# A change to a kernel

A Trainium2 kernel in raw Bass. Each change is traced through the code before it is run; then its result is given, and at the end why.

## The inputs

From the reference program:

~~~python
D_MODEL = 1024
BATCH = 1
SEQ = 256
DEPTH = 2
CHUNK = 64
N_A = DEPTH // 2
N_B = DEPTH - N_A
N_DENSE = (DEPTH + 1) // 2
N_MOE = DEPTH // 2
GMLP_CHUNK = 128
A_FFN = 6 * D_MODEL
A_HALF = A_FFN // 2
A_GROUPS = 8
A_GROUP_DIM = A_HALF // A_GROUPS
B_HEAD_DIM = 64
B_HEADS = D_MODEL // B_HEAD_DIM
Q_BLOCK = 128
D_FF = ((8 * D_MODEL // 3 + 255) // 256) * 256
N_EXPERTS = 8
TOP_K = 2
D_EXPERT = 7 * D_MODEL // 2
RMS_EPS = 1e-6
NEG_INF = -1e30
HEAD_DIM = 64
ROT_DIM = HEAD_DIM // 4
ROPE_THETA = 500000.0
DIL_GROUPS = ((128, 1), (512, 4), (2048, 16))
HEADS_PER_DIL_GROUP = 2
N_HEADS_A = len(DIL_GROUPS) * HEADS_PER_DIL_GROUP
N_HEADS_B = 6
N_HEADS_M = 4
MOBA_BLOCK = 256
MOBA_TOPK = 3
MOBA_Q_CHUNK = 32
N_MEM = 256
D_FF_2 = 4 * D_MODEL
N_BRANCH = 3
WIDTH_A = N_HEADS_A * HEAD_DIM
WIDTH_A_OUT = HEADS_PER_DIL_GROUP * HEAD_DIM
WIDTH_B = N_HEADS_B * HEAD_DIM
WIDTH_M = N_HEADS_M * HEAD_DIM
D_IN = 3 * WIDTH_A + 3 * WIDTH_B + WIDTH_M + N_BRANCH * D_MODEL
def setup_inputs(seed=0):
    out = dict(first_inputs(seed))
    for name, value in second_inputs(seed + 1).items():
        if name != "x":
            out[name + "_2"] = value
    return out
def setup_inputs(seed=0):
    import zlib
    import numpy as np
    out = dict(_drawn_inputs(seed))
    spreads = {}
    factors = {'a_v_norm_g': 3.173,
     'kv_norm_g': 8.0,
     'kv_b_f': 3.658,
     'k_norm_g': 3.925,
     'b_norm_g': 4.478,
     'q_norm_g': 8.0,
     'norm_mix_2': 3.945,
     'norm_mem_2': 8.0}
    for name, (base, spread) in spreads.items():
        noise = np.random.default_rng([zlib.crc32(name.encode()), seed]).standard_normal(out[name].shape)
        drawn = base * np.exp(spread * noise) if base else spread * noise
        out[name] = jnp.asarray(drawn.astype(out[name].dtype))
    for name, factor in factors.items():
        out[name] = (out[name] * factor).astype(out[name].dtype)
    return out
~~~

## The kernel

This version passes the check below. Parts that the changes do not touch are left out, as marked.

~~~python
from contextlib import ExitStack
import concourse.bass as bass
from concourse import mybir
F32 = mybir.dt.float32
F32R = mybir.dt.float32r
BF16 = mybir.dt.bfloat16
I32 = mybir.dt.int32
U32 = mybir.dt.uint32
ALU = mybir.AluOpType
ACT = mybir.ActivationFunctionType
AX = mybir.AxisListType
P = 128
S = 256
NT = S // P
D = 1024
KC = D // P
BANK = 512
EPS = 1e-6
DEPTH = 2
HD = 64
A_HALF = 3072
A_GROUPS = 8
# ... lines 23 to 30 left out
SLOTS = P
# ... lines 32 to 40 left out
UNIT = 2048
RING = 3
AHEAD = RING - 1
E_RAW = 7
C_ID, C_TRI, C_IOTA, C_ONES, C_COS = 0, 128, 256, 384, 640
# ... lines 46 to 48 left out
G_A, G_F, G_KV, G_B, G_BT = 0, 8, 16, 24, 32
G_M = 40
G_K, G_Q, G_BF, G_L = 48, 49, 50, 51
N_SML = G_L + DEPTH * 3 * KC
# ... lines 53 to 81 left out
FIRST, LAYER = unit_numbers()
N_FIRST, N_LAYER = len(FIRST), len(LAYER)
UNITS = {k: n for n, k in enumerate(FIRST)}
UNITS.update({k: N_FIRST + n for n, k in enumerate(LAYER)})
assert N_LAYER % RING == 0
SLOT = [n % RING for n in range(N_FIRST)] + [n % RING for n in range(N_LAYER)]
LANDED = [16 * SLOT[:n + 1].count(s) for n, s in enumerate(SLOT)]
T_FIRST = ([("nA", g) for g in range(4)] + [("wsT", i) for i in range(2)] + [("sp", j) for j in range(2 * A_GROUPS)]
           + [("au", c, b) for c in range(NA) for b in range(2)]
           + [("nF", g) for g in range(4)] + [("fu", c) for c in range(NF)]
           + [("nKV", g) for g in range(4)] + [("nB", g) for g in (2, 3, 0, 1)] + [("fT", 0)]
           + [("kT", g) for g in range(4)] + [("qT", g) for g in range(4)]
           + [("oT", g) for g in (2, 3)] + [("nM", g) for g in range(4)])
T_LAYER = ([("nX", g) for g in range(4)] + [("nMem", g) for g in range(4)]
# ... lines 96 to 102 stand in the diff
    last = [None, None]
    for where, keys in (("first", T_FIRST), ("layer", T_LAYER)):
        if where == "layer":
            last = [None, None]
        for n, k in enumerate(keys):
            bank = k[-1] % 2
            T_NUM[k] = n + (len(T_FIRST) if where == "layer" else 0)
            T_BANK[k] = bank
            T_PREV[k] = last[bank]
            last[bank] = k
number_fills()
H_FIRST = [k for k in T_FIRST if k[0] not in NOT_SPLIT]
H_LAYER = [k for k in T_LAYER if k[0] not in NOT_SPLIT]
H_NUM = {k: n for n, k in enumerate(H_FIRST + H_LAYER)}
N_HL = len(H_LAYER)
PROJ = {k: n for n, k in enumerate([("av", c) for c in range(NA)] + QKVG + [("in", c) for c in range(NQ)] + [("mk", 0)]
# ... lines 119 to 174 left out
def program(nc, x, mem, cst_d, masks_d, sml_d, gv_d, gm_d, gfin_d, a_w_spatial, kv_f, m_w_router, w_first, w_expert,
            w_layer, out):
    ctx = ExitStack()
    with ctx:
        def sb(name, shape, dt=F32):
            return ctx.enter_context(nc.sbuf_tensor(name, shape, dt))
        def sem(name):
            return ctx.enter_context(nc.semaphore(name))
        def two_views(name, shape):
            offset = (nc.sbuf_base + 31) // 32 * 32
            rounded = sb(name + "_r", shape, F32R)
            return nc.alloc_sbuf_tensor_at(name, shape, F32, offset=offset), rounded
        raw = sb("raw", [P, RING, UNIT])
        w_hi = sb("w_hi", [P, RING, UNIT], F32R)
        w_lo = sb("w_lo", [P, RING, UNIT], F32R)
        h = sb("h", [P, NT, D])
        xr, xr_hi = two_views("xr", [P, NT, D])
        x_hi = sb("x_hi", [P, KC, S], F32R)
        x_lo = sb("x_lo", [P, KC, S], F32R)
# ... lines 194 to 199 left out
        kT, kTr = two_views("kT", [P, KC, S])
        cst = sb("cst", [P, N_CST])
        sml = sb("sml", [P, N_SML])
# ... lines 203 to 216 left out
        ident = cst[:, C_ID:C_ID + P]
# ... lines 218 to 227 left out
        wsT = slab(4, A_GROUPS * P, at=D).rearrange("p (g i) -> p g i", g=A_GROUPS)
# ... lines 229 to 270 left out
        T = ctx.enter_context(nc.psum_tensor("T", [P, 2, BANK], F32))
# ... lines 272 to 275 left out
        def pair(n):
            return [U[:, t, :] for t in range(NT)] if n % 2 == 0 else [Y[:, t, :] for t in range(NT)]
# ... lines 278 to 280 left out
        def gathered(e):
# ... lines 282 to 284 left out
            tok = slice(slot * SLOTS, (slot + 1) * SLOTS)
            return x_hi[:, :, tok], x_lo[:, :, tok]
        def gather_bank(m, f):
            if m == 0 and f >= 2:
                return T[:, 3 - f, :]
            return Y[:, 3 - f % 2, :]
        def turned_gather(m, f, half):
            return gather_bank(m, f).rearrange("p (i c) -> p i c", i=2)[:, :, half * SLOTS:(half + 1) * SLOTS]
        def back_steps(e):
            return {3: (0, 1), 4: (2, 3)} if e == 0 else {1: (0, 1), 2: (2, 3)}
        def turn_step(e):
            return 5 if e == 0 else 3
        def gathered_no(m, f, half):
            if m == 0:
                return 8 - f if half else f + 1
            return 8 * m + 2 * f + half + 1
        def expert_tokens_no(e):
            return 4 * (e + 1) if e < 2 else 8 * (e // 2) + 8
        def hid_banks(key):
            return pair(1 if key[1] == 1 else 0)
# ... lines 305 to 316 stand in the diff
        s_gm = sem("s_gm")
        hg_ready = sem("hg_ready")
        s_wf = sem("s_wf")
        s_wr = sem("s_wr")
        xr_rounded = sem("xr_rounded")
        g_step = sem("g_step")
        xr_split = sem("xr_split")
        s_mem = sem("s_mem")
        s_gfin = sem("s_gfin")
        s_zero = sem("s_zero")
        s_bf = sem("s_bf")
        loaded = [sem(f"loaded{i}") for i in range(RING)]
        hi_ready = sem("hi_ready")
        lo_ready = sem("lo_ready")
        unit_used = sem("unit_used")
        t_filled = sem("t_filled")
        t_split = sem("t_split")
        t_done = sem("t_done")
# ... lines 335 to 417 left out
        def used(key, l=None):
            n = UNITS[key] + 1
            return n if l is None else l * N_LAYER + n
        def filled(key, l=None):
            n = T_NUM[key] + 1
            return n if l is None else l * N_TL + n
        def split(key, l=None):
            n = H_NUM[key] + 1
            return n if l is None else l * N_HL + n
        def proj(key, l=None):
            n = PROJ[key] + 1
            return n if l is None else l * N_PL + n
        def hid(key, l=None):
# ... lines 431 to 438 left out
        def norm_no(key, l=None):
            n = NORMS[key] + 1
            return n if l is None else l * 3 + n
        def xr_no(key, l=None):
            n = XRS[key] + 1
            return n if l is None else l * 2 + n
        def rs_no(key, l=None):
# ... lines 446 to 462 left out
        def turned_heads(name, g, half):
            bank = layer_bank(g) if name == "qT2" else T[:, T_BANK[name, g], :]
            return bank[half * HD:(half + 1) * HD, :].rearrange("p (k n) -> p k n", k=2)
        def layer_bank(g):
            return (T[:, 0, :], T[:, 1, :], U[:, 0, :], U[:, 1, :])[g]
        def odd_no(name, g, l=0):
            return {"kT": 0, "qT": 4, "qT2": 8 + 4 * l}[name] + g + 1
        def token_tile(g):
            return g // 2, 4 * (g % 2), slice(g // 2 * P, (g // 2 + 1) * P)
        def late(key, t):
            return rsn[:, LATE[key], t:t + 1]
        def sums_no(key, l=None):
            n = ["ad", "fd", "bo", "wo", "md"].index(key) + 1
            return n if l is None else l * 2 + n
        def item_no(i, l=None):
            return i + 1 if l is None else l * N_I2 + N_I1 + i + 1
        def pj_no(br, t, l):
            return (l * NT + t) * 3 + (0, 2, 1)[br] + 1
        def o0_no(l=None):
            return 2 if l is None else 2 + 2 * l + 2
        def o_no(t, l=None):
# ... lines 484 to 489 stand in the diff
            i = k % E_RAW
# ... lines 491 to 506 stand in the diff
            sp.wait_ge(xr_ready, xr_no("O"))
            sp.sem_inc(e_lo, E_RAW)
            npass = sp.alloc_register("npass")
            with sp.Fori(0, npass) as ps:
                base = sp.snap(ps * N_EU)
                for k in range(N_EU):
                    if k == E_RAW - RING:
                        sp.wait_ge(lo_ready, N_FIRST)
                    sp.wait_ge(e_lo, base + (k + 1))
                    sp.dma_start(e_raw(k), w_expert[k]).then_inc(e_loaded[k % E_RAW], 16)
                sp.wait_ge(r_done, 1)
                sp.reg_load(npass, npass_i[0:1, 0:1])
            passes = sp.value_load(npass_i[0:1, 0:1], min_val=1, max_val=2)
            units = sp.snap(passes * N_EU + (E_RAW - RING + 1))
            for l in range(DEPTH):
                for u in range(N_FIRST, N_FIRST + N_LAYER):
                    if l == 0 and u < N_FIRST + RING:
                        sp.wait_ge(e_lo, units + (u - N_FIRST))
                    if u == N_FIRST + RING:
                        sp.wait_ge(h_done, h_no("X", 1, l))
                        sp.dma_start(memr, mem.rearrange("b (t p) d -> p (b t) d", p=P)).then_inc(s_mem, 16)
                    sp.wait_ge(lo_ready, l * N_LAYER + (u + 1 - RING))
                    sp.dma_start(raw[:, unit_slot(u), :], w_layer[l, u - N_FIRST]).then_inc(loaded[unit_slot(u)], 16)
            sp.wait_ge(xr_ready, xr_no("O") + DEPTH * 2 + 1)
            sp.dma_start(out[0, 0:P, :], xr[:, 0, :]).then_inc(s_out, 16)
            sp.wait_ge(out_ready, 1)
            sp.dma_start(out[0, P:S, 0:BANK], xr[:, 1, 0:BANK]).then_inc(s_out, 16)
            sp.wait_ge(xr_ready, xr_no("O") + DEPTH * 2 + 2)
            sp.dma_start(out[0, P:S, BANK:D], xr[:, 1, BANK:D]).then_inc(s_out, 16)
            sp.wait_ge(s_out, 3 * 16)
        @block.gpsimd
        def _(pool):
            pool.wait_ge(loaded[1], 16)
# ... lines 540 to 542 left out
            pool.dma_start(cst[:, P:N_CST], cst_d[:, P:N_CST]).then_inc(s_rest, 16)
            pool.dma_start(wf, kv_f.rearrange("(kc p) n -> p kc n", p=P)).then_inc(s_wf, 16)
            pool.dma_start(wr, m_w_router[0].rearrange("(kc p) n -> p kc n", p=P)).then_inc(s_wr, 16)
            pool.memset(qz[HD:HD + 1, :, :], 1.0).then_inc(s_zero, 1)
            pool.wait_ge(ncum_ready, 1)
            pool.dma_start(kT[HD:HD + 1, :, :], ncum[0:KC, :]).then_inc(s_ncum, 16)
            pool.dma_start(k_more[HD:HD + 1, :, :], ncum[KC:HEADS, :]).then_inc(s_ncum, 16)
# ... lines 550 to 568 left out
        def _(act):
            at = [0]
            def hi(u, l=None):
                s = unit_slot(u)
                n = LANDED[u]
                act.wait_ge(loaded[s], n if l is None else l * (N_LAYER // RING * 16) + n)
                if u >= RING:
                    n = u + 1 - RING
                    act.wait_ge(unit_used, n if l is None else l * N_LAYER + n)
                act.activation(w_hi[:, s, :], raw[:, s, :], ACT.Copy).then_inc(hi_ready, 1)
# ... lines 579 to 588 left out
            def split_rows(name, dest, gain, l=None, groups=4, start=0):
                for g in range(start, groups):
                    act.wait_ge(t_filled, filled((name, g), l))
                    b = T_BANK[name, g]
                    t, k0, tok = token_tile(g)
                    if gain is None:
                        last = act.activation(dest[:, k0:k0 + 4, tok], T[:, b, :].rearrange("p (k n) -> p k n", k=4), ACT.Copy)
                    else:
                        for i in range(4):
                            last = act.activation(dest[:, k0 + i, tok], T[:, b, i * P:(i + 1) * P], ACT.Copy,
                                                  scale=gain[:, k0 + i:k0 + i + 1])
                    last.then_inc(t_split, 1)
# ... lines 601 to 606 left out
            def gains(c):
                return sml[:, c:c + KC]
            def evac(key, dest, func, banks, norm, l=None):
                ahead((*key, 1), l)
                act.wait_ge(unit_used, used((*key, 1), l))
# ... lines 612 to 614 left out
            def hidden(key, func, norm, l=None, width=BANK):
# ... lines 616 to 619 left out
                act.wait_ge(unit_used, used((*key, 1), l))
# ... lines 621 to 637 left out
            def mlp_unturned(l):
                hidden(("mu", 0), ACT.Relu, "U", l)
                for c in range(1, NU):
# ... lines 641 to 650 left out
                    if c >= 2:
                        ahead(("md", c - 2, 1), l)
                        act.wait_ge(unit_used, used(("md", c - 2, 1), l))
                    for p in range(2):
                        act.wait_ge(m_square, unturned(c, p, l))
                        act.activation(t_hi[:, hidden_columns(c % 2, p), :].rearrange("p k n -> p (k n)"), pr[:, p, :],
                                       ACT.Copy).then_inc(m_hi, 1)
                ahead(("md", NU - 2, 1), l)
            def split_hidden(key, chunks, l=None):
                buf = key[1] % 2
                for b in range(chunks // 2):
                    k = (*key, b) if chunks == 4 else key
                    act.wait_ge(t_filled, filled(k, l))
                    d = t_hi[:, 4 * buf + 2 * b:4 * buf + 2 * b + 2, :]
                    act.activation(d.rearrange("p k n -> p (k n)"), T[:, T_BANK[k], :], ACT.Copy).then_inc(t_split, 1)
            def split_o0(dest, chunks, l=None):
                act.wait_ge(o0_turned, 1 if l is None else l + 2)
                for g in range(2):
                    k = slice(4 * g, min(4 * g + 4, chunks))
                    n = k.stop - k.start
                    act.activation(dest[:, k, 0:P], Y[:, g, 0:n * P].rearrange("p (k n) -> p k n", k=n),
                                   ACT.Copy).then_inc(o0_hi, 1)
            def softmax(items, beside, l=None):
                beside(-1)
                for i in range(-1, len(items)):
# ... lines 676 to 678 left out
                    if i + 1 == len(items):
                        split_o0(*((x_hi, KC) if l is None else (t_hi, 6)), l)
                    if i + 1 == len(items):
                        break
                    t, outs = items[i + 1]
                    act.wait_ge(mx_ready, item_no(i + 1, l))
                    at_col = 0
                    for j, (o, tiles) in enumerate(outs):
                        w = len(tiles) * P
                        last = act.activation(p_sb[:, at_col:at_col + w], logit_bank[:, at_col:at_col + w], ACT.Exp,
                                              bias=nmx[:, (i + 1) % 2, j:j + 1], accum_out=sums[:, t, o:o + 1])
                        at_col += w
                    last.then_inc(p_ready, 1)
# ... lines 692 to 706 stand in the diff
            for c in range(NA):
                evac(("av", c), lambda t: v_a[:, t, c * BANK:(c + 1) * BANK], ACT.Gelu, pair(c), "A")
            root("V", NT)
            def spatial():
                for j in range(1, NT * A_GROUPS, 2):
                    t, g = j // A_GROUPS, j % A_GROUPS
                    act.wait_ge(t_filled, filled(("sp", j)))
                    act.activation(v_a[:, t, g * A_GD:(g + 1) * A_GD], spatial_bank(j), ACT.Identity,
                                   bias=sml[:, G_BT + g:G_BT + g + 1]).then_inc(sp_a, 1)
            act.wait_ge(s_bf, 2)
            mlp("au", "ad", NA, 4, 2, ACT.Gelu, "A", beside=spatial)
            split_moved("nF", x_hi, gains(G_F), ("ad", NA - 1, 0), ("ad", NA - 1, 1), ("fu", 0, 0))
            root("F", NT)
            mlp("fu", "fd", NF, 2, 1, ACT.Silu, "F")
            split_moved("nKV", x_hi, gains(G_KV), ("fd", NF - 2), ("fd", NF - 1), ("kv", 0, 0))
            root("KV", NT)
            split_rows("nB", t_hi, gains(G_B), start=2)
            def evac_part(key, banks):
# ... lines 725 to 739 left out
            def odd_heads(name, dest, g, gain):
                act.wait_ge(t_filled, filled((name, g)))
                act.activation(dest(g, 1), turned_heads(name, g, 1), ACT.Copy, scale=gain[HD:P, :]).then_inc(odd_done, 1)
# ... lines 743 to 758 left out
            def beside1(i):
                if i in (-1, 2):
                    evac_part(*{-1: (QKVG[5], pair(0)), 2: (QKVG[6], side)}[i])
                if i == 4:
                    act.wait_ge(bi_tile0, 1)
                    act.activation(gate_t[:, 0, BANK:2 * BANK], side[0], ACT.Sigmoid,
                                   scale=late("KV", 0)).then_inc(gate_tile0, 1)
# ... lines 766 to 769 left out
            act.wait_ge(unit_used, used(("bi", 3, 1)))
            act.activation(gate_t[:, 1, BANK:2 * BANK], side[1], ACT.Sigmoid, scale=late("KV", 1)).then_inc(proj_out, 1)
# ... lines 772 to 778 left out
            for t in range(NT):
                act.wait_ge(hg_ready, t + 1)
                act.activation(xr_hi[:, t, :], hg[:, t, :], ACT.Copy, scale=late("M", t)).then_inc(xr_rounded, 1)
# ... lines 782 to 786 left out
            act.wait_ge(unit_used, N_FIRST)
            act.sem_inc(e_used, RING)
            def gather_hi(m, f, half, n):
                act.wait_ge(e_gath, n)
                dest = gathered(2 * m + half)[0]
                act.activation(dest[:, 2 * f:2 * f + 2, :], turned_gather(m, f, half), ACT.Copy).then_inc(e_ghi, 1)
# ... lines 793 to 797 left out
            with act.Fori(0, npass) as ps:
# ... lines 799 to 804 left out
                def e_hi_next():
# ... lines 806 to 809 left out
                    act.activation(w_hi[:, s, :], e_raw(k), ACT.Copy).then_inc(e_hi, 1)
# ... lines 811 to 865 left out
            for l in range(DEPTH):
# ... lines 867 to 893 left out
                for g in range(4):
                    act.wait_ge(t_filled, filled(("qT2", g), l))
                    act.activation(qz[HD:P, 4 * g + 1:4 * g + 4:2, :], turned_heads("qT2", g, 1), ACT.Copy,
                                   scale=HD ** -0.5).then_inc(odd_done, 1)
# ... lines 898 to 925 left out
        def _(dve):
# ... lines 927 to 932 left out
            def lo(u, l=None):
                s = unit_slot(u)
                dve.wait_ge(hi_ready, u + 1 if l is None else l * N_LAYER + (u + 1))
                dve.tensor_tensor(w_lo[:, s, :], raw[:, s, :], w_hi[:, s, :].bitcast(F32), ALU.subtract).then_inc(lo_ready, 1)
# ... lines 937 to 965 left out
            def split_rows(name, hi_d, lo_d, gain, l=None, groups=4, start=0):
                for g in range(start, groups):
                    dve.wait_ge(t_split, split((name, g), l))
                    b = T_BANK[name, g]
                    t, k0, tok = token_tile(g)
                    if gain is None:
                        last = dve.tensor_tensor(lo_d[:, k0:k0 + 4, tok], T[:, b, :].rearrange("p (k n) -> p k n", k=4),
                                                 hi_d[:, k0:k0 + 4, tok].bitcast(F32), ALU.subtract)
                    else:
                        for i in range(4):
                            last = dve.scalar_tensor_tensor(lo_d[:, k0 + i, tok], T[:, b, i * P:(i + 1) * P],
                                                            gain[:, k0 + i:k0 + i + 1], hi_d[:, k0 + i, tok].bitcast(F32),
                                                            ALU.mult, ALU.subtract)
                            if name == "nX" and i == 1:
                                last.then_inc(x_half, 1)
                    last.then_inc(t_done, 1)
# ... lines 982 to 988 left out
            def gains(c):
                return sml[:, c:c + KC]
            def gated(key, other, l=None):
                if key != ("au", 0):
                    ahead((*key, 1), l)
                if key[1] > 0:
                    before = (key[0], key[1] - 1)
                    dve.wait_ge(t_filled, filled((*before, 1) if key[0] != "fu" else before, l))
# ... lines 997 to 1015 left out
            def mlp_unturned(l):
# ... lines 1017 to 1021 left out
                for c in range(1, NU):
                    if c == 1:
                        ahead(("mu", 1, 0), l)
                        dve.wait_ge(m_row, l + 1)
                        dve.tensor_copy(rs_row, T[:, 1, 0:S]).then_inc(m_rsb, 1)
# ... lines 1027 to 1030 left out
                    for p in range(2):
                        if p == 0:
                            dve.wait_ge(m_sum, l * (NU - 1) + c)
                        else:
                            dve.wait_ge(unit_used, used(("mu", c, 1), l))
# ... lines 1036 to 1042 left out
                    for p in range(2):
                        dve.wait_ge(m_hi, unturned(c, p, l))
                        cols = hidden_columns(c % 2, p)
                        dve.tensor_tensor(t_lo[:, cols, :].rearrange("p k n -> p (k n)"), pr[:, p, :],
                                          t_hi[:, cols, :].rearrange("p k n -> p (k n)").bitcast(F32),
                                          ALU.subtract).then_inc(m_lo, 1)
                ahead(("md", NU - 2, 1), l)
            def split_hidden(key, chunks, l=None):
                buf = key[1] % 2
                for b in range(chunks // 2):
# ... lines 1053 to 1055 left out
                    dve.tensor_tensor(t_lo[:, sl, :].rearrange("p k n -> p (k n)"), T[:, T_BANK[k], :],
                                      t_hi[:, sl, :].rearrange("p k n -> p (k n)").bitcast(F32),
                                      ALU.subtract).then_inc(t_done, 1)
            def add_and_split(before, key, after, name, gain, l=None):
# ... lines 1060 to 1063 left out
                dve.wait_ge(unit_used, used(key, l))
# ... lines 1065 to 1075 left out
            def softmax(items, beside, finish, l=None):
                for i in range(-1, len(items)):
# ... lines 1078 to 1087 left out
                                          AX.X, ALU.max, negate=True).then_inc(mx_ready, 1)
                    beside(i)
                    if i + 1 == len(items):
                        split_o0(*((x_hi, x_lo, KC) if l is None else (t_hi, t_lo, 6)), l)
                    if i >= 0 and (i + 1 == len(items) or items[i + 1][0] != items[i][0]):
                        dve.wait_ge(pv_done, item_no(i, l))
                        finish(items[i][0])
            def over_sums(t, n):
                order(dve.reciprocal(rsum[:, t, 0:n], sums[:, t, 0:n]))
                return dve.tensor_tensor(xr[:, t, 0:n * HD].rearrange("p (o d) -> p o d", d=HD),
# ... lines 1098 to 1116 stand in the diff
                if c == 3:
                    for i in range(2):
                        dve.wait_ge(t_filled, filled(("wsT", i)))
                        dve.tensor_copy(wsT[:, 4 * i:4 * i + 4, :].rearrange("p g n -> p (g n)"),
                                        T[:, T_BANK["wsT", i], :]).then_inc(t_done, 1)
                    dve.wait_ge(t_done, filled(("wsT", 1)))
                    dve.memset(wsT[HD:P, :, 0:HD], 0.0)
                dve.wait_ge(proj_out, proj(("av", c)))
                for t in range(NT):
                    vs = v_a[:, t, c * BANK:(c + 1) * BANK]
# ... lines 1127 to 1135 left out
            dve.tensor_copy(identb[:, :], ident).then_inc(s_bf, 1)
# ... lines 1137 to 1146 left out
            for j in range(0, NT * A_GROUPS, 2):
                t, g = j // A_GROUPS, j % A_GROUPS
                dve.wait_ge(t_filled, filled(("sp", j)))
                dve.tensor_scalar(v_a[:, t, g * A_GD:(g + 1) * A_GD], spatial_bank(j),
                                  sml[:, G_BT + g:G_BT + g + 1], None, ALU.add).then_inc(sp_v, 1)
            dve.wait_ge(sp_v, A_GROUPS * NT // 2)
            dve.wait_ge(sp_a, A_GROUPS * NT // 2)
            dve.sem_inc(t_done, NT * A_GROUPS)
# ... lines 1155 to 1170 left out
            dve.tensor_tensor(wf2[:, :, HEADS:2 * HEADS], wf, wf2[:, :, 0:HEADS].bitcast(F32),
                              ALU.subtract).then_inc(f_wf, 1)
# ... lines 1173 to 1191 left out
            dve.wait_ge(t_filled, filled(("fT", 0)))
            order(dve.tensor_copy(fe[0:HEADS, :], T[0:HEADS, 0, S:2 * S]))
            dve.tensor_tensor(fz[0:HEADS, :], T[0:HEADS, 0, 0:S], fe[0:HEADS, :], ALU.mult).then_inc(t_done, 1)
            dve.wait_ge(t_done, filled(("fT", 0)))
# ... lines 1196 to 1201 left out
            dve.tensor_tensor(wr2[:, :, N_EXP:2 * N_EXP], wr, wr2[:, :, 0:N_EXP].bitcast(F32),
                              ALU.subtract).then_inc(r_wr, 1)
# ... lines 1204 to 1209 left out
            dve.tensor_tensor_scan(ncum[0:HEADS, :], ones2[0:HEADS, :], fa[0:HEADS, :], 0.0, ALU.mult, ALU.subtract).then_inc(ncum_ready, 1)
            def even_heads(name, dest, g, gain):
                dve.wait_ge(t_filled, filled((name, g)))
                dve.tensor_scalar(dest(g, 0), turned_heads(name, g, 0), gain[0:HD, :], None, ALU.mult).then_inc(t_done, 1)
# ... lines 1214 to 1232 left out
            def lo_part(u, n):
                s = unit_slot(u)
                half = slice(n * UNIT // 2, (n + 1) * UNIT // 2)
# ... lines 1236 to 1323 left out
            def gather_lo(m, f, half, n):
                dve.wait_ge(e_ghi, n)
                rounded, dest = gathered(2 * m + half)
# ... lines 1327 to 1425 left out
            for l in range(DEPTH):
# ... lines 1427 to 1483 left out
                    dve.tensor_scalar(qz[0:HD, 4 * g:4 * g + 4:2, :], turned_heads("qT2", g, 0),
                                      HD ** -0.5, None, ALU.mult).then_inc(t_done, 1)
# ... lines 1486 to 1495 left out
                for g, n in ((2, 4), (3, 2)):
                    dve.wait_ge(t_split, split(("oT2", g), l))
                    k = slice(4 * (g - 2), 4 * (g - 2) + n)
                    dve.tensor_tensor(t_lo[:, k, P:S], T[:, g % 2, 0:n * P].rearrange("p (k n) -> p k n", k=n),
                                      t_hi[:, k, P:S].bitcast(F32), ALU.subtract).then_inc(t_done, 1)
# ... lines 1501 to 1505 left out
                def branch_sums(br, t):
                    if (br, t) == (1, 1):
                        dve.wait_ge(unit_used, used(("pj", 2), l))
# ... lines 1509 to 1527 left out
                dve.wait_ge(hi_ready, l * N_LAYER + (at[0] + 1))
                for n, signal in enumerate((wo_half, lo_ready)):
                    half = slice(n * UNIT // 2, (n + 1) * UNIT // 2)
                    dve.tensor_tensor(w_lo[:, s, half], raw[:, s, half], w_hi[:, s, half].bitcast(F32),
                                      ALU.subtract).then_inc(signal, 1)
# ... lines 1533 to 1548 left out
            for n in range(2):
# ... lines 1550 to 1552 left out
                else:
                    dve.wait_ge(unit_used, N_FIRST + DEPTH * N_LAYER)
# ... lines 1555 to 1567 left out
        def _(pe):
            def products(acc, a_hi, a_lo, b_hi, b_lo, first, last):
                pe.matmul(acc, a_hi, b_hi, start=first, stop=False)
                pe.matmul(acc, a_lo, b_hi, start=False, stop=False)
                return pe.matmul(acc, a_hi, b_lo, start=False, stop=last)
            def up_unit(key, hf, banks, a_hi, a_lo, l=None):
                pe.wait_ge(lo_ready, used((*key, hf), l))
                for t in range(NT):
                    last = up_tile(key, hf, t, banks, a_hi, a_lo)
                last.then_inc(unit_used, 1)
            def up_moved(key, banks, name, rows, ready, l=None):
                for t, hf in ((0, 0), (0, 1), (1, 0), (1, 1)):
                    if (t, hf) == (0, 1):
                        ready(1)
                        turn_rows(name, rows, l, start=2)
                    pe.wait_ge(lo_ready, used((*key, hf), l))
                    if name == "nX":
                        pe.wait_ge(x_half, 4 * l + 2 * t + hf + 1)
                        rest = filled((name, 2 * t + hf), l)
                    else:
                        pe.wait_ge(t_done, filled((name, 2 * t + hf), l))
                        rest = None
                    last = up_tile(key, hf, t, banks, x_hi, x_lo, rest=rest)
                    if t == 1:
                        last.then_inc(unit_used, 1)
            def turn_first(name, rows, ready, l=None):
                ready(0)
# ... lines 1595 to 1605 stand in the diff
                    w = slice(q * BANK, (q + 1) * BANK)
                    tok = slice(t * P, (t + 1) * P)
                    last = products(banks[t], a_hi[:, kc, tok], a_lo[:, kc, tok], w_hi[:, s, w], w_lo[:, s, w],
                                    kc == 0, kc == KC - 1)
                return last
            def up(key, banks, a_hi, a_lo, l=None):
                for hf in range(2):
                    up_unit(key, hf, banks, a_hi, a_lo, l)
            def beside_unit(key, hf, first, a_hi, a_lo, l=None):
                if hf == 0 and not first:
                    pe.wait_ge(proj_out, proj(key, l) - 1)
                up_unit(key, hf, side, a_hi, a_lo, l)
            def beside_half(key, hf, t, a_hi, a_lo, l=None, signal=None):
                if t == 0:
                    if hf == 0:
                        pe.wait_ge(proj_out, proj(key, l) - 1)
                    pe.wait_ge(lo_ready, used((*key, hf), l))
                last = up_tile(key, hf, t, side, a_hi, a_lo)
                if t == NT - 1:
                    last.then_inc(unit_used, 1)
                if signal is not None:
                    last.then_inc(signal, 1)
            def down_tile(key, t, a_hi, a_lo, first, final, between=None):
                s = unit_slot(UNITS[key])
                tok = slice(t * P, (t + 1) * P)
# ... lines 1631 to 1638 left out
            def down(key, a_hi, a_lo, first, final, l=None):
                pe.wait_ge(lo_ready, used(key, l))
                for t in range(NT):
                    last = down_tile(key, t, a_hi, a_lo, first, final)
                last.then_inc(unit_used, 1)
            def down_by_columns(key, t, a_hi, a_lo):
                s = unit_slot(UNITS[key])
                tok = slice(t * P, (t + 1) * P)
# ... lines 1647 to 1654 left out
            def down_last_two(keys, parts, between, l=None, split=None):
                for t in range(NT):
                    for m, key in enumerate(keys):
                        if (t, m) == (1, 1) and key == ("md", NU - 1, 1) and l == DEPTH - 1:
                            down_by_columns(key, t, *parts[m]).then_inc(unit_used, 1)
                            continue
                        if (t, m) == (0, 1) and split is not None:
                            pe.wait_ge(t_done, filled(split, l))
                        if t == 0:
                            pe.wait_ge(lo_ready, used(key, l))
                        last = down_tile(key, t, *parts[m], False, m == 1)
                        if t == 1:
                            last.then_inc(unit_used, 1)
# ... lines 1668 to 1671 left out
            def out_moved(key, turned, rows, ready, between, l=None, beside_first=False):
# ... lines 1673 to 1676 left out
                for t, i in ((0, 0), (0, 1), (1, 0), (1, 1)):
                    middle = None
                    if (t, i) == (0, 1) and key == "wo":
                        turn_second()
                        pe.wait_ge(wo_half, l + 1)
                        middle = lambda: pe.wait_ge(lo_ready, used(("wo", 1), l))
                    elif (t, i) == (0, 1):
                        pe.wait_ge(bo_half, 1)
                        def middle():
                            turn_second()
                            pe.wait_ge(lo_ready, used(("bo", 1)))
                    elif t == 0:
                        pe.wait_ge(lo_ready, used((key, i), l))
                    if t == 1 or not beside_first:
                        pe.wait_ge(t_done, filled((turned, 2 * t), l))
                    last = down_tile((key, i), t, *part(i), i == 0, False, middle)
                    if t == 1:
                        last.then_inc(unit_used, 1)
                pe.wait_ge(t_done, filled((turned, 3), l))
                down_last_two([(key, 2), (key, 3)], [part(2), part(3)], between, l)
            def fill(key, l=None):
                prev = T_PREV[key]
                if prev is not None:
                    pe.wait_ge(t_done, filled(prev, l))
                return T[:, T_BANK[key], :]
            def turn_rows(name, rows, l=None, groups=4, start=0):
                for g in range(start, groups):
                    bank = fill((name, g), l)
                    t, k0, tok = token_tile(g)
                    for i in range(4):
                        c = (k0 + i) * P
                        last = pe.transpose(bank[:, i * P:(i + 1) * P], rows[:, t, c:c + P], ident)
                    last.then_inc(t_filled, 3 if (name, g) == ("nKV", 3) else 1)
            def turn_hidden(key, chunks, l=None):
                pe.wait_ge(hid_ready, hid(key, l))
                for b in range(chunks // 2):
                    k = (*key, b) if chunks == 4 else key
                    bank = fill(k, l)
# ... lines 1715 to 1723 left out
            def up_unturned(c, l):
                for hf in range(2):
# ... lines 1726 to 1730 left out
                    for b in range(4):
# ... lines 1732 to 1738 left out
                        bank = unturned_banks(c)[b // 2][:, b % 2, :]
                        for q in range(4):
                            kc = 4 * hf + q
# ... lines 1742 to 1770 left out
            def mlp(name, dname, n_chunks, chunks, per, between, l=None, moved=None):
                def downs(c, units):
                    last_fill = (name, c, chunks // 2 - 1) if chunks == 4 else (name, c)
                    pe.wait_ge(t_done, filled(last_fill, l))
# ... lines 1775 to 1778 left out
                for c in range(n_chunks):
                    banks = hid_banks((name, c))
                    if c == 0 and moved is not None:
                        up_moved((name, 0), banks, *moved, l)
                    else:
                        if c >= 2:
                            pe.wait_ge(hid_ready, hid((name, 0 if c == 2 else c - 1), l))
                        if (name, c) == ("au", 1):
                            pe.wait_ge(proj_out, proj(("av", NA - 1)))
# ... lines 1788 to 1799 left out
                if per == 2:
                    pe.wait_ge(t_done, filled((name, c, 1), l))
                else:
                    pe.wait_ge(t_done, filled((name, c - 1), l))
# ... lines 1804 to 1807 left out
            def spatial():
                for j in range(NT * A_GROUPS):
# ... lines 1810 to 1815 left out
                    pe.matmul(spatial_bank(j), wsr[:, t, g, :], v_a[:, t, g * A_GD:(g + 1) * A_GD], start=True, stop=True)\
                        .then_inc(t_filled, 1)
# ... lines 1818 to 1822 left out
            def softmax(items, value, beside, l=None):
# ... lines 1824 to 1850 left out
                for i in range(len(items)):
# ... lines 1852 to 1859 left out
                    else:
                        turn_o0(KC if l is None else 6, l)
                    beside(i)
                    pe.wait_ge(pT_a, item_no(i, l))
                    pe.wait_ge(pT_v, item_no(i, l))
                    if i >= 1 and items[i - 1][0] != t:
                        pe.wait_ge(o_done, o_no(t - 1, l))
                    j = 0
                    for o, tiles in outs:
                        for m, tile in enumerate(tiles):
                            last = pe.matmul(o_bank[:, o * HD:(o + 1) * HD], pT_sb[:, j * P:(j + 1) * P], value(tile),
                                             start=m == 0, stop=m == len(tiles) - 1)
                            j += 1
                    last.then_inc(pv_done, 1)
# ... lines 1874 to 1900 stand in the diff
                    pe.wait_ge(s_wsp, 16)
                    for i in range(2):
                        bank = fill(("wsT", i))
                        for q in range(4):
                            last = pe.transpose(bank[:, q * P:(q + 1) * P], ws[:, 4 * i + q, :], ident)
                        last.then_inc(t_filled, 1)
            pe.wait_ge(proj_out, proj(("av", NA - 2)))
            mlp("au", "ad", NA, 4, 2, lambda: turn_first("nF", h, h_tile("A")))
            mlp("fu", "fd", NF, 2, 1, lambda: turn_first("nKV", h, h_tile("F")), moved=("nF", h, h_tile("A")))
            def forget_rows():
                pe.wait_ge(f_wf, 1)
                bank = fill(("fT", 0))
                for kc in range(KC):
                    w_f = [wf2[:, kc, n * HEADS:(n + 1) * HEADS] for n in range(2)]
                    for n, (w, part) in enumerate(((w_f[0], x_hi), (w_f[0], x_lo), (w_f[1], x_hi))):
                        last = pe.matmul(bank[0:HEADS, 0:S], w, part[:, kc, :],
                                         start=n == 0 and kc == 0, stop=n == 2 and kc == KC - 1)
# ... lines 1918 to 1921 left out
                last.then_inc(t_filled, 1)
            def turn_heads(name, rows, groups):
                for g in groups:
# ... lines 1925 to 1927 left out
                    bank = fill((name, g))
# ... lines 1929 to 1932 left out
                    last.then_inc(t_filled, 1)
            for n in range(4):
                if n == 0:
                    up_moved(QKVG[0], pair(0), "nKV", h, h_tile("F"))
                else:
                    if n == 2:
                        pe.wait_ge(t_done, filled(("nB", 1)))
# ... lines 1940 to 1956 left out
            pe.wait_ge(lo_ready, used(("kv", 3, 1)))
            up_tile(("kv", 3), 1, 0, pair(0), x_hi, x_lo)
            turn_heads("qT", q_t, range(2, 4))
            up_tile(("kv", 3), 1, 1, pair(0), x_hi, x_lo).then_inc(unit_used, 1)
            pe.wait_ge(t_done, filled(("qT", 3)))
            pe.wait_ge(odd_done, odd_no("qT", 3))
# ... lines 1963 to 1974 left out
            for t in range(NT):
# ... lines 1976 to 1979 left out
                pe.wait_ge(t_done, filled(("nM", 2 * t + 1)))
# ... lines 1981 to 1995 left out
            def gather(m, f):
                for i in range(2):
                    bank = gather_bank(m, f)[:, i * 2 * SLOTS:(i + 1) * 2 * SLOTS]
# ... lines 1999 to 2012 left out
            with pe.Fori(0, npass) as ps:
# ... lines 2014 to 2022 left out
                def e_up(g):
# ... lines 2024 to 2028 left out
                    for j in range(4):
# ... lines 2030 to 2032 left out
                        for q in range(4):
                            if g == 0 and j < 2 and q in (0, 2):
                                pe.wait_ge(e_glo, gath0 + (2 * j + q // 2 + 1))
                            kc = 4 * (j % 2) + q
# ... lines 2037 to 2120 left out
            for l in range(DEPTH):
# ... lines 2122 to 2149 left out
                for name, cols in (("qT2", q_at), ("kT2", k_at)):
                    for g in range(4):
# ... lines 2152 to 2156 left out
                        bank = layer_bank(g)
# ... lines 2158 to 2171 left out
                for g, n in ((2, 4), (3, 2)):
                    bank = fill(("oT2", g), l)
# ... lines 2174 to 2179 left out
                def branch_part(kc, t):
# ... lines 2181 to 2183 left out
                    tok = slice(t * P, (t + 1) * P)
# ... lines 2185 to 2241 left out
    for u, key in enumerate(FIRST):
# ... lines 2243 to 2255 left out
        for u, key in enumerate(LAYER):
            layer[l, u] = src[key[0]][key[1:]]
    return first, expert, layer
def kernel(**inputs):
# ... lines 2260 to 2264 left out
    sml = np.zeros((P, N_SML), f32)
# ... lines 2266 to 2268 left out
    sml[:, G_K] = np.tile(a["k_norm_g"], 2)
    sml[:, G_Q] = np.tile(a["q_norm_g"][0], 2)
# ... lines 2271 to 2289 left out
~~~

## The check

Each version is built for the chip and then run in the instruction-level simulator with its race detector on. The run must end, and the outputs must be finite and agree with the reference within bounds. A version can fail by a data race, a semaphore race, a deadlock, NaN or inf, wrong values, a read of memory that it has not written, or a refusal by the build. The simulator fills memory that was never written with NaN and refuses most reads of bytes that still belong to an earlier tile. The race detector takes semaphore waits and drains, with what follows from them, as order. Queue order serves between TensorE's matmuls and transposes, except in the row-tile case below; on another engine it does not order a compute instruction's write after an earlier compute instruction's read, whatever the distance. It also counts as data races, when nothing orders them, two engines on one PSUM bank and 32-partition quadrant, reads included; two matmuls from different row tiles of one tiling mode into one bank and quadrant; and two Pool instructions in which different Q7 cores both read or both write the same 16 partitions, the cores being counted from each operand's start partition. A wait on an engine's compute instruction covers its earlier compute instructions. Most reads of SBUF or PSUM bytes last written under another tensor's name are refused, padding included.

## Change 1, to the kernel above

~~~diff
--- before.py
+++ after.py
@@ -96,7 +96,7 @@
            + [("qT2", g) for g in range(4)] + [("kT2", g) for g in range(4)]
            + [("oT2", g) for g in (2, 3)] + [("yT", g) for g in range(4)] + [("nU", g) for g in range(4)]
            + [("mu", 0, b) for b in range(2)])
-NOT_SPLIT = ("wsT", "sp", "fT", "kT", "qT", "qT2", "kT2")
+NOT_SPLIT = ("nA", "wsT", "sp", "fT", "kT", "qT", "qT2", "kT2")
 N_TL = len(T_LAYER)
 T_NUM, T_BANK, T_PREV = {}, {}, {}
 def number_fills():
@@ -305,12 +305,16 @@
         def gate_unit(b):
             return ("in", NQ + GATES[b // 2]), b % 2
         s_const = sem("s_const")
+        s_sml = sem("s_sml")
         s_x = [sem(f"s_x{t}") for t in range(NT)]
         s_rest = sem("s_rest")
         s_warm = sem("s_warm")
-        s_half = sem("s_half")
-        half_hi = sem("half_hi")
-        half_lo = sem("half_lo")
+        s_xb = [sem(f"s_xb{t}") for t in range(NT)]
+        s_part = [sem(f"s_part{i}") for i in range(6)]
+        part_hi = sem("part_hi")
+        part_lo = sem("part_lo")
+        na_hi = sem("na_hi")
+        na_lo = sem("na_lo")
         s_mask = sem("s_mask")
         s_wsp = sem("s_wsp")
         s_gv = sem("s_gv")
@@ -484,6 +488,8 @@
             return t + 1 if l is None else l * NT + NT + t + 1
         def unit_slot(u):
             return SLOT[u]
+        def quarter(q):
+            return slice(q * BANK, (q + 1) * BANK)
         def expert_slot(k):
             return k % RING
         def e_raw(k):
@@ -491,16 +497,14 @@
             return slab(2 + i) if i < E_RAW - RING else raw[:, i - (E_RAW - RING), :]
         @block.sync
         def _(sp):
-            sp.dma_start(ident, cst_d[:, C_ID:C_ID + P]).then_inc(s_const, 16)
-            sp.dma_start(sml[:, :], sml_d).then_inc(s_const, 16)
-            sp.dma_start(h[:, 0, :], x[0, 0:P, :]).then_inc(s_x[0], 16)
-            half = slice(0, UNIT // 2)
-            sp.dma_start(raw[:, 0, half], w_first[0, :, half]).then_inc(s_half, 16)
-            half = slice(UNIT // 2, UNIT)
-            sp.dma_start(raw[:, 0, half], w_first[0, :, half]).then_inc(loaded[0], 16)
-            for u in range(1, N_FIRST):
-                if u == 1:
-                    sp.dma_start(h[:, 1, :], x[0, P:S, :]).then_inc(s_x[1], 16)
+            for u, halves in ((0, s_x), (1, s_xb)):
+                for t in range(NT):
+                    c = slice(u * BANK, (u + 1) * BANK)
+                    sp.dma_start(h[:, t, c], x[0, t * P:(t + 1) * P, c]).then_inc(halves[t], 16)
+                for q in range(4):
+                    landed = s_part[3 * u + q] if q < 3 else loaded[u]
+                    sp.dma_start(raw[:, u, quarter(q)], w_first[u, :, quarter(q)]).then_inc(landed, 16)
+            for u in range(2, N_FIRST):
                 if u >= RING:
                     sp.wait_ge(lo_ready, u + 1 - RING)
                 sp.dma_start(raw[:, unit_slot(u), :], w_first[u]).then_inc(loaded[unit_slot(u)], 16)
@@ -692,15 +696,20 @@
             def pT_copy(i, l):
                 act.wait_ge(p_turned, item_no(i, l))
                 act.activation(pT_sb[:, 0:BANK], U[:, 0, :], ACT.Copy).then_inc(pT_a, 1)
-            act.wait_ge(s_const, 32)
+            act.dma_start(ident, cst_d[:, C_ID:C_ID + P]).then_inc(s_const, 16)
+            act.dma_start(sml[:, :], sml_d).then_inc(s_sml, 16)
+            act.wait_ge(s_sml, 16)
             act.activation(sd[:, 0:1], sml[:, 0:1], ACT.Copy)
-            split_rows("nA", x_hi, gains(G_A), groups=2)
-            for n, (landed, signal) in enumerate(((s_half, half_hi), (loaded[0], hi_ready))):
-                half = slice(n * UNIT // 2, (n + 1) * UNIT // 2)
-                act.wait_ge(landed, 16)
-                act.activation(w_hi[:, 0, half], raw[:, 0, half], ACT.Copy).then_inc(signal, 1)
-            split_rows("nA", x_hi, gains(G_A), start=2)
-            hi(1)
+            for kc in range(KC):
+                u, q = kc // 4, kc % 4
+                act.wait_ge(t_filled, filled(("nA", 2 * u + kc % 2)))
+                if q >= 2:
+                    act.wait_ge(na_lo, 2 * u + q - 1)
+                act.activation(x_hi[:, kc, :], T[:, kc % 2, q // 2 * S:(q // 2 + 1) * S], ACT.Copy,
+                               scale=sml[:, G_A + kc:G_A + kc + 1]).then_inc(na_hi, 1)
+                act.wait_ge(s_part[3 * u + q] if q < 3 else loaded[u], 16)
+                act.activation(w_hi[:, u, quarter(q)], raw[:, u, quarter(q)], ACT.Copy)\
+                    .then_inc(part_hi if q < 3 else hi_ready, 1)
             at[0] = 2
             ahead(("av", 0, 0))
             root("A", NT)
@@ -1098,19 +1107,22 @@
                                          o_bank[:, 0:n * HD].rearrange("p (o d) -> p o d", d=HD),
                                          rsum[:, t, 0:n].unsqueeze(2).to_broadcast([P, n, HD]), ALU.mult)
             dve.memset(t_lo[:, 4:8, :].bitcast(F32), 0.0).then_inc(s_warm, 1)
-            dve.wait_ge(s_const, 32)
-            split_rows("nA", x_hi, x_lo, gains(G_A), groups=2)
-            for n, (rounded, signal) in enumerate(((half_hi, half_lo), (hi_ready, lo_ready))):
-                half = slice(n * UNIT // 2, (n + 1) * UNIT // 2)
-                dve.wait_ge(rounded, 1)
-                dve.tensor_tensor(w_lo[:, 0, half], raw[:, 0, half], w_hi[:, 0, half].bitcast(F32),
-                                  ALU.subtract).then_inc(signal, 1)
-            split_rows("nA", x_hi, x_lo, gains(G_A), start=2)
-            lo(1)
+            dve.wait_ge(s_sml, 16)
+            for kc in range(KC):
+                u, q = kc // 4, kc % 4
+                dve.wait_ge(na_hi, kc + 1)
+                dve.scalar_tensor_tensor(x_lo[:, kc, :], T[:, kc % 2, q // 2 * S:(q // 2 + 1) * S],
+                                         sml[:, G_A + kc:G_A + kc + 1], x_hi[:, kc, :].bitcast(F32),
+                                         ALU.mult, ALU.subtract).then_inc(na_lo if q < 2 else t_done, 1)
+                dve.wait_ge(*((part_hi, 3 * u + q + 1) if q < 3 else (hi_ready, u + 1)))
+                dve.tensor_tensor(w_lo[:, u, quarter(q)], raw[:, u, quarter(q)], w_hi[:, u, quarter(q)].bitcast(F32),
+                                  ALU.subtract).then_inc(part_lo if q < 3 else lo_ready, 1)
             at[0] = 2
             ahead(("av", 0, 0))
+            dve.wait_ge(s_const, 16)
             for t in range(NT):
                 dve.wait_ge(s_x[t], 16)
+                dve.wait_ge(s_xb[t], 16)
             row_scale(h, "A")
             for c in range(NA):
                 ahead(("av", c, 1))
@@ -1595,11 +1607,9 @@
                 turn_rows(name, rows, l, groups=2)
             def h_tile(stage, l=None):
                 return lambda t: pe.wait_ge(h_done, h_no(stage, t, l))
-            def up_tile(key, hf, t, banks, a_hi, a_lo, in_halves=False, rest=None):
+            def up_tile(key, hf, t, banks, a_hi, a_lo, rest=None):
                 s = unit_slot(UNITS[(*key, hf)])
                 for q in range(4):
-                    if in_halves and q == 2:
-                        pe.wait_ge(lo_ready, 1)
                     if rest is not None and q == 2:
                         pe.wait_ge(t_done, rest)
                     kc = 4 * hf + q
@@ -1874,27 +1884,37 @@
             def keep_warm(n, bank=U[:, 0, :]):
                 for i in range(n):
                     pe.matmul(bank, t_lo[:, 6, 0:P], t_lo[:, 4:6, :].rearrange("p k n -> p (k n)"), start=True, stop=True)
+            def turn_x(groups):
+                for g in groups:
+                    bank = fill(("nA", g))
+                    for i in range(2):
+                        for t in range(NT):
+                            if g == 0 and i == 0:
+                                pe.wait_ge(s_x[t], 16)
+                            if g == 2 and i == 0:
+                                pe.wait_ge(s_xb[t], 16)
+                            c = (4 * (g // 2) + g % 2 + 2 * i) * P
+                            last = pe.transpose(bank[:, i * S + t * P:i * S + (t + 1) * P], h[:, t, c:c + P], ident)
+                    last.then_inc(t_filled, 1)
             pe.wait_ge(s_warm, 1)
-            keep_warm(9)
-            pe.wait_ge(s_const, 32)
-            x_rows = lambda t: pe.wait_ge(s_x[t], 16)
-            turn_first("nA", h, x_rows)
-            keep_warm(12)
-            x_rows(1)
-            turn_rows("nA", h, start=2)
-            keep_warm(2)
+            keep_warm(7)
+            pe.wait_ge(s_const, 16)
+            turn_x(range(2))
+            keep_warm(4)
             for c in range(NA):
                 if c == 0:
-                    for hf in range(2):
+                    for kc in range(KC):
+                        u, q = kc // 4, kc % 4
+                        if kc == 4:
+                            turn_x(range(2, 4))
+                        pe.wait_ge(*((na_lo, 2 * u + q + 1) if q < 2 else (t_done, filled(("nA", 2 * u + q - 2)))))
+                        pe.wait_ge(*((part_lo, 3 * u + q + 1) if q < 3 else (lo_ready, u + 1)))
                         for t in range(NT):
-                            start = (hf, t) == (0, 0)
-                            if start:
-                                pe.wait_ge(half_lo, 1)
-                            elif t == 0:
-                                pe.wait_ge(lo_ready, used(("av", 0, hf)))
-                            pe.wait_ge(t_done, filled(("nA", 2 * t + hf)))
-                            last = up_tile(("av", 0), hf, t, pair(0), x_hi, x_lo, in_halves=start)
-                        last.then_inc(unit_used, 1)
+                            tok = slice(t * P, (t + 1) * P)
+                            last = products(pair(0)[t], x_hi[:, kc, tok], x_lo[:, kc, tok],
+                                            w_hi[:, u, quarter(q)], w_lo[:, u, quarter(q)], kc == 0, kc == KC - 1)
+                        if q == 3:
+                            last.then_inc(unit_used, 1)
                 else:
                     project(("av", c), c, x_hi, x_lo)
                 if c == 2:
~~~

### Trace

1. The diff, in order.
- `NOT_SPLIT` gains "nA", so `H_NUM` and `split()` shift by 4.
- Semaphores: `s_sml`, `s_xb[2]`, `s_part[6]`, `part_hi`, `part_lo`, `na_hi`, `na_lo` are added; `s_half`, `half_hi`, `half_lo` go.
- `quarter(q)` gives 512 columns.
- SP loads h in four pieces and raw slots 0 and 1 in quarters; `ident` and `sml` move to the ACT queue.
- ACT and DVE split x per `kc` from T banks `kc % 2`, and split units 0 and 1 by quarters.
- `up_tile` loses `in_halves`.
- PE: `turn_x` replaces the turns, and the c == 0 projection runs in `kc` order.

2. Numbering. `T_FIRST` still starts with nA 0..3, so `filled` is 1, 2, 3, 4 with banks 0, 1, 0, 1. The removed `split_rows("nA", ...)` gave `t_split` four increments; the new ACT loop gives none, and `H_FIRST` drops the same four keys. Printed waits go through `split(...)`, so they move together. `N_HL` comes from `H_LAYER`, unaltered. Resolved.

3. Transpose layout. `c = (4 * (g // 2) + g % 2 + 2 * i) * P`: g=0 holds kc 0 and 2, g=1 holds 1 and 3, g=2 holds 4 and 6, g=3 holds 5 and 7, each at `i*S + t*P`. The reader takes `T[:, kc % 2, q // 2 * S:...]`: kc 2 gives bank 0, 256:512, i=1; kc 5 gives bank 1, 0:256, i=0; kc 7 gives bank 1, 256:512. All agree, and the ACT wait `2 * u + kc % 2` picks g = 0, 1, 0, 1, 2, 3, 2, 3.

4. Inputs of the turn. g 0 and 1 read h columns 0:512; g == 0 waits both `s_x[t]`. g 2 and 3 read 512:1024; g == 2 waits both `s_xb[t]`. The SP pieces are `slice(u * BANK, ...)` with exactly those semaphores. `ident` has `pe.wait_ge(s_const, 16)`, one DMA of 16. Each of these semaphores has a single DMA in the printed lines, so the full count means the whole piece landed.

5. Can ACT and DVE read one T bank together? The Trainium skill's PSUM page makes any two different engines on one bank and quadrant a collision, reads included. Bank 0, first half: ACT kc 0, then DVE kc 0 after `na_hi` 1. ACT kc 1 is on bank 1, free. ACT kc 2 returns to bank 0 with `na_lo >= 2*0+2-1 = 1`, which DVE kc 0 raises. ACT kc 3 waits `na_lo` 2, from DVE kc 1. ACT kc 4 waits `t_filled` 3, and PE's g=2 fill waits `t_done` 1, raised by DVE kc 2. ACT kc 5 waits `t_filled` 4, behind `t_done` 2 from DVE kc 3. ACT kc 6 waits `na_lo` 3 (DVE kc 4), kc 7 waits 4 (DVE kc 5). Every pair on one bank is separated.

6. Can PE overwrite a T bank still being read? `fill(("nA", 2))` waits `t_done` 1; DVE kc 2 gives it and itself waited `na_hi` 3, which covers ACT kc 0 to 2. g=3 waits 2, covering kc 3. Afterwards wsT 0 needs `t_done` 3 (DVE kc 6) and wsT 1 needs 4 (kc 7). Total is 4, as `filled(("nA", 3))` requires.

7. Weight quarters. ACT waits `s_part[0,1,2]`, `loaded[0]`, `s_part[3,4,5]`, `loaded[1]`, matching SP's `3 * u + q`. `part_hi` rises at kc 0, 1, 2, 4, 5, 6; DVE waits 1, 2, 3, `hi_ready` 1, then 4, 5, 6, `hi_ready` 2. `part_lo` follows alike, and `lo_ready` ends at 2, equal to the removed code plus `lo(1)`. So `at[0] = 2` still fits on both engines.

8. Slot reuse. SP's unit 3 into raw slot 0 waits `lo_ready` 1, raised by DVE at kc 3, behind `hi_ready` 1, which covers ACT's four reads. Unit 4 waits 2, raised at kc 7. ACT's `hi(3)` waits `unit_used` 1, raised by PE's last product at kc 3. Does Pool's `loaded[1] >= 16` stay clean? Unit 4 can only add after `lo_ready` 2, hence after the first 16 arrived.

9. PE product operands. kc 0, 1 wait `na_lo` 1, 2; kc 2, 3 wait `t_done` 1, 2; kc 4, 5 wait `na_lo` 3, 4; kc 6, 7 wait `t_done` 3, 4. Each is raised by the DVE instruction writing `x_lo[:, kc]`, which waited on `na_hi` for `x_hi[:, kc]`. The weight wait sits beside it: 1, 2, 3, `lo_ready` 1, 4, 5, 6, `lo_ready` 2. Columns match the old formula `kc = 4*hf+q`, `w = q*BANK`.

10. Accumulation. `pair(0)` is U banks 0 and 1, one group each, open together but in different banks; start only at kc 0, stop at kc 7. `turn_x(range(2, 4))` sits in the middle and writes T, so its clearing of written bits touches other banks. `keep_warm(4)` writes U bank 0 before kc 0, whose start clears the bank. Its inputs are `t_lo` 4:8, set before `s_warm`. `unit_used` rises at q == 3 twice, so the ACT evacuation's wait for 2 covers all products.

11. Deadlock? PE's g=2 turn comes after products kc 0 to 3, which need DVE kc 3, ACT kc 3, `t_filled` 2 and DMAs only. ACT kc 4 needs `t_filled` 3, given next. The ACT queue starts its two DMAs before waiting on `s_sml`. No cycle.

12. Remaining waits. DVE lost `s_const` 32; it reads `sml` after `s_sml` 16, and `identb` is copied after the later `s_const` 16. `row_scale(h, "A")` follows both `s_x` and `s_xb`. ACT reads `sml` after `s_sml`. A left-out line waiting `s_const` 32 or using a removed name cannot be judged; none is printed.

13. Legality. `scalar_tensor_tensor` has one PSUM tensor, one SBUF tensor and an SBUF pointer scalar, all starting at partition 0, `[P, 256]` throughout. The ACT write is SBUF F32R as before. DMA from ACT is hardware-generated and copies without a cast. Net growth is ten semaphores; the total is not printed.

14. Weighing. The riskiest new access is ACT kc 2 and 3 re-reading a bank DVE still reads; `act.wait_ge(na_lo, 2 * u + q - 1)` closes it. No fault was found on printed lines; residual risk lies in left-out uses of `s_const`. The forecast is a pass.

Verdict before the run: it passes the check (chance of passing: 90 in 100).

### Result

The version passed the check.

## Why change 1 passed

A near version failed with a data race:

~~~text
PsumBankConflict: PSUM bank conflict (core 0): DVE READ(T) and the earlier Activation READ(T) both use PSUM bank 6, partitions 0-31, and nothing orders them: the earlier instruction is Activation instruction #6 and engine DVE is only synchronized with Activation instructions through #4.
Prior Instruction I-1927 : ACT Activation wait:S[t_filled]>=1 out=[dt.float32r@x_hi_set+256:[[2048, 128], [1, 256]]] in=[dt.float32@T_set+256:[[1024, 128], [1, 256]], 0, dt.float32@sml_set+1:[[99, 128], [1, 1]], 0] func=ActivationFunctionType.Copy  update:S[na_hi]++1
[cut]
~~~

From that version to this one (the hunks that bear on the fault; one other is left out):

~~~diff
--- before.py
+++ after.py
@@ -703,6 +703,8 @@
             for kc in range(KC):
                 u, q = kc // 4, kc % 4
-                act.wait_ge(t_filled, filled(("nA", kc // 2)))
-                act.activation(x_hi[:, kc, :], T[:, kc // 2 % 2, kc % 2 * S:(kc % 2 + 1) * S], ACT.Copy,
+                act.wait_ge(t_filled, filled(("nA", 2 * u + kc % 2)))
+                if q >= 2:
+                    act.wait_ge(na_lo, 2 * u + q - 1)
+                act.activation(x_hi[:, kc, :], T[:, kc % 2, q // 2 * S:(q // 2 + 1) * S], ACT.Copy,
                                scale=sml[:, G_A + kc:G_A + kc + 1]).then_inc(na_hi, 1)
                 act.wait_ge(s_part[3 * u + q] if q < 3 else loaded[u], 16)
@@ -1110,7 +1112,7 @@
                 u, q = kc // 4, kc % 4
                 dve.wait_ge(na_hi, kc + 1)
-                dve.scalar_tensor_tensor(x_lo[:, kc, :], T[:, kc // 2 % 2, kc % 2 * S:(kc % 2 + 1) * S],
+                dve.scalar_tensor_tensor(x_lo[:, kc, :], T[:, kc % 2, q // 2 * S:(q // 2 + 1) * S],
                                          sml[:, G_A + kc:G_A + kc + 1], x_hi[:, kc, :].bitcast(F32),
-                                         ALU.mult, ALU.subtract).then_inc(na_lo if kc % 2 == 0 else t_done, 1)
+                                         ALU.mult, ALU.subtract).then_inc(na_lo if q < 2 else t_done, 1)
                 dve.wait_ge(*((part_hi, 3 * u + q + 1) if q < 3 else (hi_ready, u + 1)))
                 dve.tensor_tensor(w_lo[:, u, quarter(q)], raw[:, u, quarter(q)], w_hi[:, u, quarter(q)].bitcast(F32),
@@ -1892,5 +1894,5 @@
                             if g == 2 and i == 0:
                                 pe.wait_ge(s_xb[t], 16)
-                            c = (2 * g + i) * P
+                            c = (4 * (g // 2) + g % 2 + 2 * i) * P
                             last = pe.transpose(bank[:, i * S + t * P:i * S + (t + 1) * P], h[:, t, c:c + P], ident)
                     last.then_inc(t_filled, 1)
~~~

The rule comes from the check and the Trainium skill's PSUM page: two engines may not use one bank and quadrant at once, reads included.

The fragile place is ACT reading `T` for one `kc` while DVE still reads it for an earlier one. In the near version both used `T[:, kc // 2 % 2, kc % 2 * S:...]`, so kc 0 and 1 shared a bank. The message shows ACT's kc 1 read (`x_hi_set+256`, `T_set+256`, `sml_set+1`) with only `S[t_filled]>=1`. The DVE read is likely kc 0, released by `na_hi` 1, which does not cover ACT's kc 1.

Here both use `T[:, kc % 2, q // 2 * S:...]`, and the transpose column `(4 * (g // 2) + g % 2 + 2 * i) * P` matches, so consecutive `kc` alternate banks. ACT returns to a bank at kc 2, 3, 6 and 7 behind `act.wait_ge(na_lo, 2 * u + q - 1)`, values 1, 2, 3 and 4, raised by DVE's kc 0, 1, 4 and 5. At kc 4 and 5 the order runs through `t_filled` 3 and 4, whose fills wait for `t_done` 1 and 2 from DVE's kc 2 and 3. The new bank layout without the `na_lo` wait was not run.

On a chip. No chip run of this version is shown, and a pass in the simulator leaves that open.

The trace in hindsight. The forecast was right. Step 5 decided it: it asked whether ACT and DVE could read one bank together and paired every return to a bank with a `na_lo` or `t_filled` wait. Step 3 confirmed that writer and readers agree on the layout. Step 12 left open any unprinted wait for `s_const` 32 or use of a removed name; the pass rules out one that stops the build or hangs the run. Step 13 left the semaphore total open; the build accepted it.

To carry over. When two engines both read one PSUM bank and quadrant in a per-chunk pipeline, check that the first engine's next chunk lies in another bank or quadrant, or that its read is ordered with the second engine's read (it waits for that read, or that read waits for it too), and that the same holds at each return to a bank, since disjoint columns and reads on both sides do not remove the conflict.
